# A change to a kernel

A Trainium2 kernel in Tile for eight cores. Each change is traced through the code before it is run; then its result is given, and at the end why.

## The inputs

From the reference program:

~~~python
D_MODEL = 1024
BATCH = 1
SEQ = 2048
DEPTH = 1
EXPAND = 2
D_MIX = EXPAND * D_MODEL
W_CONF = D_MIX // 2
W_HYENA = D_MIX - W_CONF
N_GROUPS_CONF = 8
N_GROUPS_HYENA = 8
CONF_KERNEL = 31
HYENA_ORDER = 2
HYENA_SHORT_KERNEL = 3
FILTER_EMB_DIM = 33
FILTER_ORDER = 64
FILTER_SIN_W = 1.0
DECAY_TARGET = 1e-2
FAST_DECAY_PCT = 0.3
SLOW_DECAY_PCT = 1.5
NORM_EPS = 1e-5
D_IN_PROJ = 3 * W_CONF + (HYENA_ORDER + 1) * W_HYENA + W_HYENA
SPLIT_IDX = [W_CONF, 2 * W_CONF, 3 * W_CONF, 3 * W_CONF + (HYENA_ORDER + 1) * W_HYENA]
kernel_name = "hybrid_conformer_hyena_block"
_first_inputs = setup_float32
_narrow_inputs = setup_float32
~~~

The reference program's inputs, by name, type and shape, before any split over the cores:

~~~text
x: bfloat16 [1, 2048, 1024]
norm_g: bfloat16 [1, 1024]
w_in: bfloat16 [1, 1024, 7168]
conf_dw_w: bfloat16 [1, 31, 1024]
conf_dw_b: bfloat16 [1, 1024]
conf_ln_g: bfloat16 [1, 1024]
conf_ln_b: bfloat16 [1, 1024]
hy_short_w: bfloat16 [1, 3, 3072]
hy_short_b: bfloat16 [1, 3072]
filt_w1: bfloat16 [1, 33, 64]
filt_b1: bfloat16 [1, 64]
filt_freq1: bfloat16 [1, 64]
filt_w2: bfloat16 [1, 64, 64]
filt_b2: bfloat16 [1, 64]
filt_freq2: bfloat16 [1, 64]
filt_w3: bfloat16 [1, 64, 64]
filt_b3: bfloat16 [1, 64]
filt_freq3: bfloat16 [1, 64]
filt_w_out: bfloat16 [1, 64, 2048]
hy_deltas: bfloat16 [1, 2, 1024]
hy_skip: bfloat16 [1, 1024]
hy_norm_g: bfloat16 [1, 1024]
w_out: bfloat16 [1, 2048, 1024]
final_g: bfloat16 [1024]
~~~

## The kernel

This version passes the check below. Lines that stand in the diff are not repeated here, as marked.

~~~python
import numpy as np
# ... lines 2 to 7 stand in the diff
AF = mybir.ActivationFunctionType
NPBF = ml_dtypes.bfloat16
EPS = 1e-5
WIN = 98
NWIN = 21
GROUPS = [list(range(8))]
def input_shard_spec():
    return {}
def _consts():
    b = np.arange(128)
    k1 = np.arange(128)
    th = 2 * np.pi * np.outer(b, k1) / 128
    th16 = 2 * np.pi * np.outer(b, 16 + 32 * k1) / 4096
    C, S, C16, S16 = np.cos(th), np.sin(th), np.cos(th16), np.sin(th16)
    dft = np.stack([C, S, -S, C16, -S16, C16.T, -S16.T], axis=1)
    F1 = np.zeros((128, 16, 2, 128))
    Fi = np.zeros((128, 16, 2, 128))
    a = np.arange(16)
    for g in range(16):
        for bl in range(8):
            for j in range(16):
                ph = 2 * np.pi * ((8 * g + bl) * j / 4096 + a * j / 32)
                F1[bl * 16 + a, g, 0, bl * 16 + j] = np.cos(ph)
                Fi[bl * 16 + j, g, 0, bl * 16 + a] = np.cos(ph) * (1 if j == 0 else 2) / 4096
                if j == 0:
                    F1[bl * 16 + a, g, 1, bl * 16] = (-1.0) ** a
                    Fi[bl * 16, g, 1, bl * 16 + a] = (-1.0) ** a / 4096
                else:
                    F1[bl * 16 + a, g, 1, bl * 16 + j] = -np.sin(ph)
                    Fi[bl * 16 + j, g, 1, bl * 16 + a] = -2 * np.sin(ph) / 4096
    n = np.arange(128)
    kre, kim = np.arange(65), np.arange(1, 64)
    D1 = np.concatenate([np.cos(2 * np.pi * np.outer(n, kre) / 128), -np.sin(2 * np.pi * np.outer(n, kim) / 128)], 1)
    D2 = np.concatenate([-np.sin(2 * np.pi * np.outer(n, kre) / 128), np.cos(2 * np.pi * np.outer(n, kim) / 128)], 1)
    D2[:, 0] = 0
    D2[:, 64] = 0
    ere = np.where((kre == 0) | (kre == 64), 1.0, 2.0)
    i = np.arange(WIN)
    DI = np.concatenate([ere[:, None] * np.cos(2 * np.pi * np.outer(kre, i) / 128), -2 * np.sin(2 * np.pi * np.outer(kim, i) / 128)], 0) * (0.5 / 128)
    jt = np.arange(31)
    GA = np.concatenate([np.cos(2 * np.pi * np.outer(jt, kre) / 128), np.cos(2 * np.pi * np.outer(jt, kim) / 128)], 1)
    GB = np.concatenate([-np.sin(2 * np.pi * np.outer(jt, kre) / 128), np.sin(2 * np.pi * np.outer(jt, kim) / 128)], 1)
    L = 2048
    q = np.arange(128)
    order = np.concatenate([128 * (q % 16) + 8 * g + q // 16 for g in range(16)])
    t = np.linspace(0.0, 1.0, L).astype(np.float32)
    w = (2.0 * np.pi / L) * np.arange(L)
    f = np.linspace(1e-4, 15, 16)
    z = np.concatenate([t[:, None], np.cos(w[:, None] * f), -np.sin(w[:, None] * f)], 1)
    zT = z[order].T.astype(np.float32)
    tn = -t[order].astype(np.float64)
    parts, rest = [], tn
    for _ in range(3):
        p = rest.astype(NPBF)
        parts.append(p)
        rest = rest - p.astype(np.float64)
    tn3 = np.stack(parts)
    eye = np.eye(128)
    center = eye - 1 / 128
    ones = np.full((128, 128), 1 / 128)
    cst = np.concatenate([dft.reshape(128, -1), D1, D2, DI, eye, center, ones], 1)
    return dict(
        F1=F1.reshape(128, -1).astype(NPBF), Fi=Fi.reshape(128, -1).astype(NPBF), cst=cst.astype(NPBF),
        GAB=np.concatenate([GA, GB], 1).astype(NPBF), zT=zT, tn3=tn3.astype(NPBF),
    )
def kernel(tc, ins, outs):
    nc = tc.nc
    out = outs[0]
    cn = {k: nc.inline_tensor(np.ascontiguousarray(v), name="cn_" + k) for k, v in _consts().items()}
    pid = nc.partition_id()
    def ch(n=128):
        return bass.ds(pid * n, n)
    with (
        tc.sbuf_pool(name="cp", bufs=1) as cp,
        tc.sbuf_pool(name="wk", bufs=2) as wk,
        tc.psum_pool(name="pm", bufs=4) as pm,
        tc.psum_pool(name="pf", bufs=4) as pf,
        tc.tile_pool(name="dr", bufs=1, space=bass.MemoryType.DRAM) as dr,
    ):
        def mmt(name="mm"):
            return pm.tile([128, 512], F32, name="mm", tag="mm")
        def fft_t():
            return pf.tile([128, 512], F32, name="ft", tag="ft")
        P0, P1 = "natural_log_exp_and_others", "silu_and_others"
        ph_state = dict(pre=None, ins=[])
        def after(x, y, sync=False):
            cls = mybir.DependencyClass.Sync if sync else mybir.DependencyClass.NoSync
            tc.add_manual_dep(x.ins, y.ins.name, mybir.DependencyInfo(cls, mybir.DependencyReason.DATA), reason="order")
        def act_phase(name):
            p = nc.scalar.preload_act_table_set(name)
            for i in ph_state["ins"]:
                after(p, i)
            if ph_state["pre"] is not None:
                after(p, ph_state["pre"])
            ph_state["pre"], ph_state["ins"] = p, []
        def act(*args, **kw):
            i = nc.scalar.activation(*args, **kw)
            after(i, ph_state["pre"])
            ph_state["ins"].append(i)
            return i
        act_phase(P0)
# ... lines 109 to 114 stand in the diff
        dft = cst[:, 0:896].rearrange("p (m k) -> p m k", m=7)
# ... lines 116 to 123 stand in the diff
        nc.scalar.dma_start(out=adl_b[:], in_=ins["hy_deltas"][:, :, ch()].broadcast_to([3, 2, 128]))
        epst = cp.tile([128, 1], F32, name="epst")
        nc.vector.memset(epst[:], EPS)
        zf = cp.tile([33, 256], F32, name="zf")
        nc.sync.dma_start(out=zf[:], in_=cn["zT"][:, bass.ds(pid * 256, 256)])
        fw_b = cp.tile([64, 192], BF, name="fw_b")
        nc.gpsimd.memset(fw_b[:, 0:64], 0.0)
        fp_b = cp.tile([64, 6], BF, name="fp_b")
        wall = cp.tile([128, 7, 8, 128], BF, name="wall")
        names = ["val", "gate", "cz", "x0", "x1", "v", "hz"]
        def load_w(nm):
            s = names.index(nm)
            return nc.sync.dma_start(
                out=wall[:, s],
                in_=ins["w_in"][0, :, bass.ds(pid * 128 + 1024 * s, 128)].rearrange("(k p) c -> p k c", p=128),
            )
        nc.sync.dma_start(out=fw_b[0:33, 0:64], in_=ins["filt_w1"][0])
        nc.sync.dma_start(out=fp_b[:, 0:1], in_=ins["filt_b1"][0].unsqueeze(1))
        nc.sync.dma_start(out=fp_b[:, 3:4], in_=ins["filt_freq1"][0].unsqueeze(1))
        load_w("v")
        load_w("x1")
        for l in (1, 2):
# ... lines 146 to 158 stand in the diff
                nc.vector.scalar_tensor_tensor(u[:], x_t[i][:, sl], ss[i][:], ngb[:, sl], AL.mult, AL.mult)
                pt = pf.tile([128, 512], BF, name="ftb", tag="ft")
                for k in range(4):
# ... lines 162 to 168 stand in the diff
            for e in range(2):
                g = 2 * gg + e
                nc.tensor.matmul(pe[:, 256 * e:256 * e + 256], lhsT=tn3[:, 128 * g:128 * g + 128], rhs=adl[:], start=True, stop=True)
            act(dc[:, gg], pe[:], AF.Exp)
        act_phase(P1)
        MAG = 1.5 * 2.0 ** 23
# ... lines 175 to 181 stand in the diff
            nc.vector.tensor_scalar(fpl[:, 1:2], fp_b[:, 3 + l:4 + l], 1.0 / (2 * np.pi), None, AL.mult)
            ps = fft_t()
            kk = 33 if l == 0 else 64
            nc.tensor.matmul(ps[:64, :256], lhsT=fw[:kk, :], rhs=prev[:], start=True, stop=True)
            u = wk.tile([64, 256], F32, name="mu", tag="xb")
            nc.vector.tensor_scalar(u[:], ps[:64, :256], fpl[:, 0:1], fpl[:, 1:2], AL.add, AL.mult)
            km = wk.tile([64, 256], F32, name="mk", tag="sq")
            nc.vector.tensor_scalar(km[:], u[:], MAG, None, AL.add)
            r = wk.tile([64, 256], F32, name="mr", tag="rs")
            nc.vector.scalar_tensor_tensor(r[:], km[:], MAG, u[:], AL.subtract, AL.subtract)
            nxt = h3 if l == 2 else wk.tile([64, 256], F32, name="mh", tag="sa")
            act(nxt[:], r[:], AF.Sin, scale=-6.283185)
            prev = nxt
        h3a = cp.tile([64, 8, 256], BF, name="h3a", tag="mixc")
        ua = [[cp.tile([128, 8, 4, 128], BF, name=f"ua{i}{kh}") for kh in range(2)] for i in range(2)]
        trig = {}
        with tc.collective(replica_groups=GROUPS, shared_outs=[h3a[:]] + [ua[i][kh][:] for i in range(2) for kh in range(2)], sems=5) as cc:
            incs = []
            for i in range(2):
                for kh in range(2):
                    incs.append(cc.remote_dma_broadcast_einops(ua[i][kh][:], uT[i][kh][:], remote_sem=cc.sems[2 * i + kh], repeat="R p k t -> S p R k t"))
                    trig[i, kh] = cc.last_trigger
            ih = cc.remote_dma_broadcast_einops(h3a[:], h3[:], remote_sem=cc.sems[4], repeat="R p a -> S p R a")
            for i in range(2):
                for kh in range(2):
                    cc.wait_inc(cc.sems[2 * i + kh], incs[2 * i + kh], acquire=[ua[i][kh][:]])
            cc.wait_inc(cc.sems[4], ih, acquire=[h3a[:]])
        def gated(dma, t):
            after(dma, t, sync=True)
# ... lines 211 to 221 stand in the diff
        gated(nc.sync.dma_start(out=F1[:], in_=cn["F1"][:, :].rearrange("p (g r m) -> p g r m", g=16, r=2)), trig[1, 0])
        for nm in ["val", "gate"]:
            gated(load_w(nm), trig[1, 0])
        gated(nc.sync.dma_start(out=cst[:, :NC1], in_=cn["cst"][:, :NC1]), trig[1, 0])
        cw = cp.tile([31, 128], BF, name="cw")
        gated(nc.sync.dma_start(out=cw[:], in_=ins["conf_dw_w"][0, :, ch()]), trig[1, 1])
        gab = cp.tile([31, 256], BF, name="gab")
# ... lines 229 to 234 stand in the diff
            return pr[:, 3 * j + s:3 * j + s + 1]
        def proj_k(ps, s, i, hh, ks):
            for k in ks:
                nc.tensor.matmul(
                    ps[:], lhsT=wall[:, s, k, :],
                    rhs=ua[i][k // 4][:, 4 * hh:4 * hh + 4, k % 4, :], start=(k == 0), stop=(k == 7),
                )
        def proj_ct(s, i, hh):
            ps = mmt()
            proj_k(ps, s, i, hh, range(8))
            return ps
        class Short:
            def __init__(self, nm, s3, tg):
                self.s, self.s3 = names.index(nm), s3
                self.p = cp.tile([128, 2050], BF, name="p_" + nm, tag="p_" + tg)
                self.h = cp.tile([128, 2048], BF, name="h_" + nm, tag="h_" + tg)
                nc.gpsimd.memset(self.p[:, 0:1], 0.0)
                nc.gpsimd.memset(self.p[:, 2049:2050], 0.0)
            def evac(self, c, ps):
                nc.scalar.activation(self.p[:, 1 + 512 * c:513 + 512 * c], ps[:], AF.Copy)
                nc.scalar.activation(self.h[:, 512 * c:512 * c + 512], ps[:], AF.Identity, scale=sw(1, self.s3), bias=pr[:, 9 + self.s3:10 + self.s3])
            def conv(self, half):
                sl = slice(0, 1023) if half == 0 else slice(1023, 2048)
                p, h = self.p, self.h
                nc.vector.scalar_tensor_tensor(h[:, sl], p[:, sl], sw(0, self.s3), h[:, sl], AL.mult, AL.add)
                nc.vector.scalar_tensor_tensor(h[:, sl], p[:, sl.start + 2:sl.stop + 2], sw(2, self.s3), h[:, sl], AL.mult, AL.add)
        sv, sx1 = Short("v", 2, "v"), Short("x1", 1, "x1")
        for i in range(2):
            tiles = [(q, c, mmt()) for q in (sv, sx1) for c in range(2)]
            for kh in range(2):
                for q, c, ps in tiles:
                    proj_k(ps, q.s, i, c, range(4 * kh, 4 * kh + 4))
            for q, c, ps in tiles:
                q.evac(2 * i + c, ps)
            for q in (sv, sx1):
                q.conv(i)
        z = cp.tile([128, 2048], BF, name="z")
        zo = z[:].rearrange("p (n a) -> p a n", a=16)
# ... lines 273 to 278 stand in the diff
            for e in range(2):
                g = 2 * gg + e
                nc.tensor.matmul(ph[:, 256 * e:256 * e + 256], lhsT=h3a[:, g // 2, 128 * (g % 2):128 * (g % 2) + 128],
                                 rhs=wfo[:].rearrange("f s c -> f (s c)"), start=True, stop=True)
# ... lines 283 to 309 stand in the diff
        def spec_re(ps, A, j0, off, w):
            sl = slice(off, off + w)
            lo = 1 if j0 == 0 else 0
            nc.tensor.matmul(ps[:], lhsT=C, rhs=A[:, 0, j0:j0 + 4, sl], start=True, stop=False)
            nc.tensor.matmul(ps[:, lo * 128:], lhsT=S, rhs=A[:, 1, j0 + lo:j0 + 4, sl], start=False, stop=True)
        def spec_im(ps, A, j0, off, w):
            sl = slice(off, off + w)
# ... lines 317 to 334 stand in the diff
            pt = pf.tile([128, 1024], BF, name="ftb", tag="ft")
            for e in range(8):
                nc.tensor.transpose(pt[:, 128 * e:128 * e + 128], zv[:, 8 * gg + e], ident)
            nc.vector.tensor_copy(zT[:, 8 * gg:8 * gg + 8, :].rearrange("p g c -> p (g c)"), pt[:])
        A2 = cp.tile([128, 2, 16, 128], BF, name="A2", tag="sd")
        A3 = cp.tile([128, 2, 16, 128], BF, name="A3")
        aD = dr.tile([2, 16, 128, 128], BF, name="aD")
        for r in range(2):
            for gg in range(4):
                ps = fft_t()
                for e in range(4):
                    g = 4 * gg + e
                    nc.tensor.matmul(ps[:, 128 * e:128 * e + 128], lhsT=F1[:, g, r, :], rhs=zT[:, g, :], start=True, stop=True)
# ... lines 348 to 353 stand in the diff
        def prod(sl):
            tt = nc.vector.tensor_tensor
            T1, T2 = T12[:, 0, :sl.stop - sl.start], T12[:, 1, :sl.stop - sl.start]
            tt(Yr[:, sl], Xr[:, sl], Kr[:, sl], AL.mult)
            tt(T1, Xi[:, sl], Ki[:, sl], AL.mult)
            tt(Yr[:, sl], Yr[:, sl], T1, AL.subtract)
            tt(Yi[:, sl], Xr[:, sl], Ki[:, sl], AL.mult)
            tt(T2, Xi[:, sl], Kr[:, sl], AL.mult)
            tt(Yi[:, sl], Yi[:, sl], T2, AL.add)
        for j0 in range(0, 16, 4):
            if j0 == 8:
                ps = fft_t()
                nc.tensor.matmul(ps[:, 0:128], lhsT=C16, rhs=A3[:, 1, 0, :], start=True, stop=True)
                nc.tensor.matmul(ps[:, 128:256], lhsT=nS16, rhs=A3[:, 1, 0, :], start=True, stop=True)
                evac(Xr[:, 16, :], ps[:, 0:128])
                evac(Xi[:, 16, :], ps[:, 128:256])
            ps = fft_t()
            spec_re(ps, A3, j0, 0, 128)
            evac(Xr[:, j0:j0 + 4, :].rearrange("p j c -> p (j c)"), ps[:])
            ps = fft_t()
            spec_im(ps, A3, j0, 0, 128)
            evac(Xi[:, j0:j0 + 4, :].rearrange("p j c -> p (j c)"), ps[:])
            if j0 == 4:
                prod(slice(0, 8))
        prod(slice(8, 17))
        B3 = cp.tile([128, 2, 16, 128], BF, name="B3", tag="A3")
        B2 = cp.tile([128, 2, 16, 128], BF, name="B2", tag="sd")
        bD = dr.tile([2, 16, 128, 128], BF, name="bD")
        for j0 in range(0, 16, 4):
            sl = slice(j0, j0 + 4)
            lo = 1 if j0 == 0 else 0
            ps = fft_t()
            nc.tensor.matmul(ps[:], lhsT=C, rhs=Yr[:, sl], start=True, stop=False)
            nc.tensor.matmul(ps[:], lhsT=nS, rhs=Yi[:, sl], start=False, stop=True)
            evac(B3[:, 0, sl].rearrange("p j c -> p (j c)"), ps[:])
            ps = fft_t()
            if lo:
                nc.tensor.matmul(ps[:, 0:128], lhsT=C16T, rhs=Yr[:, 16], start=True, stop=False)
                nc.tensor.matmul(ps[:, 0:128], lhsT=nS16T, rhs=Yi[:, 16], start=False, stop=True)
            sl1 = slice(j0 + lo, j0 + 4)
            nc.tensor.matmul(ps[:, 128 * lo:], lhsT=S, rhs=Yr[:, sl1], start=True, stop=False)
            nc.tensor.matmul(ps[:, 128 * lo:], lhsT=C, rhs=Yi[:, sl1], start=False, stop=True)
            evac(B3[:, 1, sl].rearrange("p j c -> p (j c)"), ps[:])
# ... lines 397 to 435 stand in the diff
        for w0 in range(0, NWIN, 4):
            n = min(4, NWIN - w0)
            for (D, Y, kx) in ((D1, YP, 0), (D2, YQ, 1)):
                ps = fft_t()
                nc.tensor.matmul(ps[:, :128 * n], lhsT=D, rhs=aw[:, w0:w0 + n, :], start=True, stop=True)
# ... lines 441 to 448 stand in the diff
        for w0 in range(0, NWIN, 5):
            n = min(5, NWIN - w0)
            t0 = WIN * w0
            T = min(WIN * n, 2048 - t0)
            chunks.append((t0, T))
            ps = fft_t()
            for e in range(n):
                W = min(WIN, T - WIN * e)
                nc.tensor.matmul(ps[:, WIN * e:WIN * e + W], lhsT=YP[:, w0 + e, :], rhs=DI[:, :W], start=True, stop=False)
                nc.tensor.matmul(ps[:, WIN * e:WIN * e + W], lhsT=YQ[:, w0 + e, :], rhs=DI[:, :W], start=False, stop=True)
            xb = wk.tile([128, 490], BF, name="xb")
            nc.scalar.activation(xb[:, :T], ps[:, :T], AF.Identity, bias=pr[:, 12:13])
            pc = fft_t()
            nc.tensor.matmul(pc[:, :T], lhsT=center, rhs=xb[:, :T], start=True, stop=True)
            sq = wk.tile([128, 490], BF, name="sq")
            nc.scalar.activation(sq[:, :T], pc[:, :T], AF.Square)
            pv = fft_t()
            nc.tensor.matmul(pv[:, :T], lhsT=ones, rhs=sq[:, :T], start=True, stop=True)
            ln = wk.tile([128, 490], F32, name="ln")
            act(ln[:, :T], pv[:, :T], AF.Ln, bias=epst[:])
# ... lines 469 to 500 stand in the diff
        yxv = yx[:].rearrange("p (a g b) -> p g b a", a=16, g=16)
        x0v = hx0[:].rearrange("p (a g b) -> p g b a", a=16, g=16)
        for g in range(16):
            if g % 4 == 0:
                ps = fft_t()
            e = g % 4
            for r in range(2):
                nc.tensor.matmul(ps[:, 128 * e:128 * e + 128], lhsT=B2[:, r, g, :], rhs=Fi[:, g, r, :], start=(r == 0), stop=(r == 1))
            nc.vector.tensor_tensor(yxv[:, g], ps[:, 128 * e:128 * e + 128].rearrange("p (b a) -> p b a", b=8), x0v[:, g], AL.mult)
        for c in range(4):
            sl = slice(512 * c, 512 * c + 512)
            sq = wk.tile([128, 512], BF, name="sqh", tag="sq")
            nc.scalar.activation(sq[:], yx[:, sl], AF.Square)
            pv = fft_t()
            nc.tensor.matmul(pv[:], lhsT=ones, rhs=sq[:], start=True, stop=True)
            ln = wk.tile([128, 512], F32, name="lnh", tag="ln")
            act(ln[:], pv[:], AF.Ln, bias=epst[:])
            rs = wk.tile([128, 512], BF, name="rsh", tag="rs")
            act(rs[:], ln[:], AF.Exp, scale=-0.5)
            gy = wk.tile([128, 512], BF, name="gy", tag="sa")
            nc.vector.tensor_tensor(gy[:], yx[:, sl], ghz[:, sl], AL.mult)
            nc.vector.tensor_tensor(mixh[:, sl], gy[:], rs[:], AL.mult)
        with tc.collective(replica_groups=GROUPS, shared_outs=[mha_t[:]], sems=2) as cc:
            for i in range(2):
                inc = cc.remote_dma_broadcast_einops(mha[i], mixh[:, 1024 * i:1024 * i + 1024], remote_sem=cc.sems[i], rearrange="R p (S t) -> S p R t")
                cc.wait_inc(cc.sems[i], inc, acquire=[mha[i]])
        def halves(t, d, tag):
            return [[cp.tile([128] + d, BF, name=f"{t}{i}{n}", tag=f"{tag}{i}{n}") for n in range(2)] for i in range(2)]
        ob = halves("ob", [512], "uT")
        oa = halves("oa", [8, 512], "ua")
        hs = [cp.tile([128, 1024], F32, name=f"hs{i}", tag=["YQ", "p_x1"][i]) for i in range(2)]
        fs = cp.tile([128, 2, 2], F32, name="fs")
        fr = cp.tile([128, 2], F32, name="fr")
        pso = [[mmt() for n in range(2)] for i in range(2)]
        for h in range(2):
            for i in range(2):
                for n in range(2):
                    src = (mca, mha)[h][i]
                    for k in range(8):
                        nc.tensor.matmul(pso[i][n][:], lhsT=src[:, k, :], rhs=wout[h][:, k, 512 * n:512 * n + 512], start=(h + k == 0), stop=(h + k == 8))
        for i in range(2):
            for n in range(2):
                sl = slice(512 * n, 512 * n + 512)
                nc.vector.tensor_tensor(hs[i][:, sl], pso[i][n][:], x_t[i][:, sl], AL.add)
                junk = wk.tile([128, 512], BF, name="junk", tag="ln")
                nc.scalar.activation(junk[:], hs[i][:, sl], AF.Square, accum_out=fs[:, i, n:n + 1])
                nc.vector.tensor_tensor(hs[i][:, sl], hs[i][:, sl], fgb[:, sl], AL.mult)
            nc.vector.tensor_tensor(fr[:, i:i + 1], fs[:, i, 0:1], fs[:, i, 1:2], AL.add)
            act(fr[:, i:i + 1], fr[:, i:i + 1], AF.Ln, scale=1.0 / 1024, bias=epst[:])
# ... lines 550 to 560 stand in the diff
~~~

## The check

Each version is built for the chip and then run in the instruction-level simulator with its race detector on. The run must end, and the outputs must be finite and agree with the reference within bounds. A version can fail by a data race, a semaphore race, a deadlock, NaN or inf, wrong values, a read of memory that it has not written, or a refusal by the build. The simulator fills memory that was never written with NaN and refuses most reads of bytes that still belong to an earlier tile. Tile gives a tile its slot at its first write; tiles of one tag take their slots in the order in which the code first writes them, while other ready work may be reordered; a deadlock over slots is found when the kernel is built. The race detector takes semaphore waits and drains, with what follows from them, as order. Queue order serves between TensorE's matmuls and transposes, except in the row-tile case below; on another engine it does not order a compute instruction's write after an earlier compute instruction's read, whatever the distance. It also counts as data races, when nothing orders them, two engines on one PSUM bank and 32-partition quadrant, reads included; two matmuls from different row tiles of one tiling mode into one bank and quadrant; and two Pool instructions in which different Q7 cores both read or both write the same 16 partitions, the cores being counted from each operand's start partition. A wait on an engine's compute instruction covers its earlier compute instructions. Most reads of SBUF or PSUM bytes last written under another tensor's name are refused, padding included.

## Change 1, to the kernel above

~~~diff
--- before.py
+++ after.py
@@ -2,6 +2,7 @@
 import ml_dtypes
 import concourse.bass as bass
 from concourse import mybir
+from concourse.libnrt import PhysicalAddress, get_dma_mask_from_physical, logical_to_physical_core_id
 BF = mybir.dt.bfloat16
 F32 = mybir.dt.float32
 AL = mybir.AluOpType
@@ -109,6 +110,8 @@
         x_t = [cp.tile([128, 1024], BF, name=f"x{i}") for i in range(2)]
         for i in range(2):
             nc.sync.dma_start(out=x_t[i][:], in_=ins["x"][0, bass.ds(pid * 128 + 1024 * i, 128), :])
+        ngb = cp.tile([128, 1024], BF, name="ngb")
+        nc.sync.dma_start(out=ngb[:], in_=ins["norm_g"][0:1, :].broadcast_to([128, 1024]))
         NC1 = 7 * 128 + 256 + WIN
         cst = cp.tile([128, NC1 + 384], BF, name="cst")
         nc.sync.dma_start(out=cst[:, NC1:], in_=cn["cst"][:, NC1:])
@@ -116,8 +119,6 @@
         D1, D2 = cst[:, 896:1024], cst[:, 1024:1152]
         DI = cst[:, 1152:1152 + WIN]
         ident, center, ones = (cst[:, NC1 + 128 * m:NC1 + 128 * m + 128] for m in range(3))
-        ngb = cp.tile([128, 1024], BF, name="ngb")
-        nc.scalar.dma_start(out=ngb[:], in_=ins["norm_g"][0:1, :].broadcast_to([128, 1024]))
         tn3 = cp.tile([3, 2048], BF, name="tn3")
         nc.scalar.dma_start(out=tn3[:], in_=cn["tn3"][:, :])
         adl_b = cp.tile([3, 2, 128], BF, name="adl_b")
@@ -146,13 +147,21 @@
             nc.sync.dma_start(out=fw_b[:, 64 * l:64 * l + 64], in_=ins[f"filt_w{l + 1}"][0])
             nc.sync.dma_start(out=fp_b[:, l:l + 1], in_=ins[f"filt_b{l + 1}"][0].unsqueeze(1))
             nc.sync.dma_start(out=fp_b[:, 3 + l:4 + l], in_=ins[f"filt_freq{l + 1}"][0].unsqueeze(1))
+        pb = cp.tile([128, 16], BF, name="pb")
+        nc.sync.dma_start(out=pb[:, 0:9], in_=ins["hy_short_w"][0].rearrange("j (s c) -> j s c", s=3)[:, :, ch()].rearrange("j s c -> c (j s)"))
+        nc.sync.dma_start(out=pb[:, 9:12], in_=ins["hy_short_b"][0].rearrange("(s c) -> s c", s=3)[:, ch()].rearrange("s c -> c s"))
+        for i, nm in enumerate(["conf_dw_b", "conf_ln_g", "conf_ln_b", "hy_norm_g"]):
+            nc.sync.dma_start(out=pb[:, 12 + i:13 + i], in_=ins[nm][0, ch()].unsqueeze(1))
         uT = [[cp.tile([128, 4, 128], BF, name=f"uT{i}{kh}") for kh in range(2)] for i in range(2)]
         ss = [cp.tile([128, 1], F32, name=f"ss{i}") for i in range(2)]
+        last = None
         for i in range(2):
             junk = wk.tile([128, 1024], BF, name="junk", tag="ln")
-            nc.scalar.activation(junk[:], x_t[i][:], AF.Square, accum_out=ss[i][:])
+            sq_i = nc.scalar.activation(junk[:], x_t[i][:], AF.Square, accum_out=ss[i][:])
+            if last is not None:
+                after(sq_i, last)
             act(ss[i][:], ss[i][:], AF.Ln, scale=1.0 / 1024, bias=epst[:])
-            act(ss[i][:], ss[i][:], AF.Exp, scale=-0.5)
+            last = act(ss[i][:], ss[i][:], AF.Exp, scale=-0.5)
             for kh in range(2):
                 u = wk.tile([128, 512], BF, name="un")
                 sl = slice(512 * kh, 512 * kh + 512)
@@ -162,7 +171,7 @@
                     nc.tensor.transpose(pt[:, 128 * k:128 * k + 128], u[:, 128 * k:128 * k + 128], ident)
                 nc.vector.tensor_copy(uT[i][kh][:].rearrange("p k t -> p (k t)"), pt[:])
         adl = cp.tile([3, 256], BF, name="adl")
-        act(adl[:], adl_b[:].rearrange("p s c -> p (s c)"), AF.Abs)
+        after(act(adl[:], adl_b[:].rearrange("p s c -> p (s c)"), AF.Abs), last)
         dc = cp.tile([128, 8, 512], F32, name="dc", tag="big")
         for gg in range(8):
             pe = fft_t()
@@ -175,7 +184,7 @@
         h3 = cp.tile([64, 256], BF, name="h3")
         prev = zf
         for l in range(3):
-            fw = wk.tile([64, 64], F32, name="fw")
+            fw = wk.tile([64, 64], F32, name="fw", bufs=1)
             nc.gpsimd.tensor_copy(fw[:], fw_b[:, 64 * l:64 * l + 64])
             fpl = wk.tile([64, 2], F32, name="fpl")
             nc.vector.tensor_copy(fpl[:, 0:1], fp_b[:, l:l + 1])
@@ -211,11 +220,6 @@
             return dma
         wfo = cp.tile([64, 2, 128], BF, name="wfo")
         gated(nc.sync.dma_start(out=wfo[:], in_=ins["filt_w_out"][0].rearrange("f (s c) -> f s c", s=2)[:, :, ch()]), trig[0, 1])
-        pb = cp.tile([128, 16], BF, name="pb")
-        gated(nc.sync.dma_start(out=pb[:, 0:9], in_=ins["hy_short_w"][0].rearrange("j (s c) -> j s c", s=3)[:, :, ch()].rearrange("j s c -> c (j s)")), trig[0, 1])
-        nc.sync.dma_start(out=pb[:, 9:12], in_=ins["hy_short_b"][0].rearrange("(s c) -> s c", s=3)[:, ch()].rearrange("s c -> c s"))
-        for i, nm in enumerate(["conf_dw_b", "conf_ln_g", "conf_ln_b", "hy_norm_g"]):
-            nc.sync.dma_start(out=pb[:, 12 + i:13 + i], in_=ins[nm][0, ch()].unsqueeze(1))
         skip = cp.tile([1, 128], BF, name="skip")
         gated(nc.sync.dma_start(out=skip[:], in_=ins["hy_skip"][0:1, ch()]), trig[0, 1])
         F1 = cp.tile([128, 16, 2, 128], BF, name="F1")
@@ -229,6 +233,10 @@
         gated(nc.sync.dma_start(out=gab[:], in_=cn["GAB"][:, :]), trig[1, 1])
         for nm in ["cz", "x0", "hz"]:
             gated(load_w(nm), trig[1, 1])
+        wout = [cp.tile([128, 8, 1024], BF, name="wout0"), None]
+        def load_wout(i):
+            return nc.sync.dma_start(out=wout[i][:], in_=ins["w_out"][0, 1024 * i:1024 * i + 1024, :].rearrange("(k p) n -> p k n", p=128))
+        gated(load_wout(0), trig[1, 1])
         pr = cp.tile([128, 16], F32, name="pr")
         nc.vector.tensor_copy(pr[:], pb[:])
         def sw(j, s):
@@ -273,6 +281,13 @@
         hvv, hxv = (q.h[:].rearrange("p (a n) -> p a n", a=16) for q in (sv, sx1))
         nc.vector.tensor_tensor(zo[:, 0:7], hvv[:, 0:7], hxv[:, 0:7], AL.mult)
         nc.vector.tensor_tensor(zo[:, 7:16], hvv[:, 7:16], hxv[:, 7:16], AL.mult)
+        cnt = [0]
+        def evac(dst, src):
+            cnt[0] += 1
+            if cnt[0] % 2:
+                nc.scalar.activation(dst, src, AF.Copy)
+            else:
+                nc.vector.tensor_copy(dst, src)
         sd = cp.tile([128, 16, 2, 128], BF, name="sd")
         for gg in range(8):
             ph = fft_t()
@@ -283,27 +298,8 @@
             hd = wk.tile([128, 2, 2, 128], BF, name="hd")
             nc.vector.tensor_tensor(hd[:].rearrange("p a s c -> p (a s c)"), ph[:], dc[:, gg], AL.mult)
             nc.gpsimd.tensor_tensor(sd[:, 2 * gg:2 * gg + 2, 0, :], hd[:, :, 0, :], hd[:, :, 1, :], AL.add)
-            nc.gpsimd.tensor_tensor(sd[:, 2 * gg:2 * gg + 2, 1, :], hd[:, :, 0, :], hd[:, :, 1, :], AL.subtract)
+            nc.vector.tensor_tensor(sd[:, 2 * gg:2 * gg + 2, 1, :], hd[:, :, 0, :], hd[:, :, 1, :], AL.subtract)
         nc.vector.tensor_tensor(sd[0:1, 0, 0, :], sd[0:1, 0, 0, :], skip[:], AL.add)
-        cnt = [0]
-        def evac(dst, src):
-            cnt[0] += 1
-            if cnt[0] % 2:
-                nc.scalar.activation(dst, src, AF.Copy)
-            else:
-                nc.vector.tensor_copy(dst, src)
-        fA3 = cp.tile([128, 2, 16, 256], BF, name="fA3", tag="big")
-        fD = dr.tile([2, 16, 128, 256], BF, name="fD")
-        for r in range(2):
-            for gg in range(8):
-                ps = fft_t()
-                for e in range(2):
-                    g = 2 * gg + e
-                    nc.tensor.matmul(ps[:, 256 * e:256 * e + 256], lhsT=F1[:, g, r, :], rhs=sd[:, g].rearrange("p s c -> p (s c)"), start=True, stop=True)
-                fa = wk.tile([128, 2, 256], BF, name="fa", bufs=3)
-                evac(fa[:].rearrange("p g c -> p (g c)"), ps[:])
-                nc.sync.dma_start(out=fD[r, 2 * gg:2 * gg + 2].rearrange("g p c -> p g c"), in_=fa[:])
-            nc.sync.dma_start(out=fA3[:, r], in_=fD[r].rearrange("g (b j) c -> (g b) (j c)", b=8).rearrange("b (j c) -> b j c", j=16))
         C, S, nS, C16, nS16, C16T, nS16T = (dft[:, m, :] for m in range(7))
         Kr = cp.tile([128, 17, 128], BF, name="Kr")
         Ki = cp.tile([128, 17, 128], BF, name="Ki")
@@ -317,18 +313,6 @@
             lo = 1 if j0 == 0 else 0
             nc.tensor.matmul(ps[:], lhsT=nS, rhs=A[:, 0, j0:j0 + 4, sl], start=True, stop=False)
             nc.tensor.matmul(ps[:, lo * 128:], lhsT=C, rhs=A[:, 1, j0 + lo:j0 + 4, sl], start=False, stop=True)
-        for j0 in range(0, 16, 4):
-            ps = fft_t()
-            spec_re(ps, fA3, j0, 0, 128)
-            evac(Kr[:, j0:j0 + 4, :].rearrange("p j c -> p (j c)"), ps[:])
-            ps = fft_t()
-            spec_im(ps, fA3, j0, 128, 128)
-            evac(Ki[:, j0:j0 + 4, :].rearrange("p j c -> p (j c)"), ps[:])
-        ps = fft_t()
-        nc.tensor.matmul(ps[:, 0:128], lhsT=C16, rhs=fA3[:, 1, 0, 0:128], start=True, stop=True)
-        nc.tensor.matmul(ps[:, 128:256], lhsT=nS16, rhs=fA3[:, 1, 0, 128:256], start=True, stop=True)
-        evac(Kr[:, 16, :], ps[:, 0:128])
-        evac(Ki[:, 16, :], ps[:, 128:256])
         zT = cp.tile([128, 16, 128], BF, name="zT")
         zv = z[:].rearrange("p (g m) -> p g m", g=16)
         for gg in range(2):
@@ -348,6 +332,51 @@
                 evac(A2[:, r, 4 * gg:4 * gg + 4, :].rearrange("p g c -> p (g c)"), ps[:])
             nc.sync.dma_start(out=aD[r].rearrange("g p c -> p g c"), in_=A2[:, r])
             nc.sync.dma_start(out=A3[:, r], in_=aD[r].rearrange("g (b j) c -> (g b) (j c)", b=8).rearrange("b (j c) -> b j c", j=16))
+        fA3 = cp.tile([128, 2, 16, 256], BF, name="fA3", tag="big")
+        fD = dr.tile([2, 16, 128, 256], BF, name="fD")
+        for r in range(2):
+            for gg in range(8):
+                if gg % 2 == 0:
+                    fa = wk.tile([128, 4, 256], BF, name="fa")
+                ps = fft_t()
+                for e in range(2):
+                    g = 2 * gg + e
+                    nc.tensor.matmul(ps[:, 256 * e:256 * e + 256], lhsT=F1[:, g, r, :], rhs=sd[:, g].rearrange("p s c -> p (s c)"), start=True, stop=True)
+                e0 = 2 * (gg % 2)
+                evac(fa[:, e0:e0 + 2].rearrange("p g c -> p (g c)"), ps[:])
+                if gg % 2:
+                    nc.gpsimd.dma_start(out=fD[r, 2 * gg - 2:2 * gg + 2].rearrange("g p c -> p g c"), in_=fa[:])
+            nc.gpsimd.dma_start(out=fA3[:, r], in_=fD[r].rearrange("g (b j) c -> (g b) (j c)", b=8).rearrange("b (j c) -> b j c", j=16))
+        aT = cp.tile([128, 16, 128], BF, name="aT", tag="p_v")
+        cD = dr.tile([15 + 2048 + 25, 128], BF, name="cD")
+        zr = cp.tile([25, 128], BF, name="zr")
+        nc.gpsimd.memset(zr[:], 0.0)
+        nc.gpsimd.dma_start(out=cD[0:15, :], in_=zr[0:15, :])
+        nc.gpsimd.dma_start(out=cD[2063:2088, :], in_=zr[:])
+        for i in range(2):
+            for h2 in range(4):
+                ps = mmt()
+                for e in range(2):
+                    R = 2 * h2 + e
+                    for k in range(8):
+                        nc.tensor.matmul(ps[:, 256 * e:256 * e + 256], lhsT=ua[i][k // 4][:, R, k % 4, :], rhs=wall[:, 0:2, k, :], start=(k == 0), stop=(k == 7))
+                pv = ps[:].rearrange("p (e s c) -> p e s c", e=2, s=2)
+                th = wk.tile([128, 2, 128], BF, name="th")
+                act(th[:], pv[:, :, 1, :], AF.Tanh, scale=0.5)
+                nc.vector.scalar_tensor_tensor(aT[:, 8 * i + 2 * h2:8 * i + 2 * h2 + 2, :], th[:], 1.0, pv[:, :, 0, :], AL.add, AL.mult)
+            nc.gpsimd.dma_start(out=cD[15 + 1024 * i:15 + 1024 * i + 1024, :].rearrange("(e p) c -> p e c", p=128), in_=aT[:, 8 * i:8 * i + 8])
+        for j0 in range(0, 16, 4):
+            ps = fft_t()
+            spec_re(ps, fA3, j0, 0, 128)
+            evac(Kr[:, j0:j0 + 4, :].rearrange("p j c -> p (j c)"), ps[:])
+            ps = fft_t()
+            spec_im(ps, fA3, j0, 128, 128)
+            evac(Ki[:, j0:j0 + 4, :].rearrange("p j c -> p (j c)"), ps[:])
+        ps = fft_t()
+        nc.tensor.matmul(ps[:, 0:128], lhsT=C16, rhs=fA3[:, 1, 0, 0:128], start=True, stop=True)
+        nc.tensor.matmul(ps[:, 128:256], lhsT=nS16, rhs=fA3[:, 1, 0, 128:256], start=True, stop=True)
+        evac(Kr[:, 16, :], ps[:, 0:128])
+        evac(Ki[:, 16, :], ps[:, 128:256])
         XY = cp.tile([128, 4, 17, 128], BF, name="XY", tag="big")
         Xr, Xi, Yr, Yi = (XY[:, m] for m in range(4))
         T12 = cp.tile([128, 2, 9, 128], BF, name="T12", tag="T12")
@@ -397,39 +426,24 @@
         for r in range(2):
             nc.sync.dma_start(out=bD[r].rearrange("g (b j) c -> (g b) (j c)", b=8).rearrange("b (j c) -> b j c", j=16), in_=B3[:, r])
             nc.sync.dma_start(out=B2[:, r], in_=bD[r].rearrange("g p c -> p g c"))
-        aT = cp.tile([128, 16, 128], BF, name="aT", tag="p_v")
-        cD = dr.tile([15 + 2048 + 25, 128], BF, name="cD")
-        zr = cp.tile([25, 128], BF, name="zr")
-        nc.gpsimd.memset(zr[:], 0.0)
-        nc.sync.dma_start(out=cD[0:15, :], in_=zr[0:15, :])
-        nc.sync.dma_start(out=cD[2063:2088, :], in_=zr[:])
-        for i in range(2):
-            for h2 in range(4):
-                ps = mmt()
-                for e in range(2):
-                    R = 2 * h2 + e
-                    for k in range(8):
-                        nc.tensor.matmul(ps[:, 256 * e:256 * e + 256], lhsT=ua[i][k // 4][:, R, k % 4, :], rhs=wall[:, 0:2, k, :], start=(k == 0), stop=(k == 7))
-                pv = ps[:].rearrange("p (e s c) -> p e s c", e=2, s=2)
-                th = wk.tile([128, 2, 128], BF, name="th")
-                act(th[:], pv[:, :, 1, :], AF.Tanh, scale=0.5)
-                nc.vector.scalar_tensor_tensor(aT[:, 8 * i + 2 * h2:8 * i + 2 * h2 + 2, :], th[:], 1.0, pv[:, :, 0, :], AL.add, AL.mult)
-            nc.sync.dma_start(out=cD[15 + 1024 * i:15 + 1024 * i + 1024, :].rearrange("(e p) c -> p e c", p=128), in_=aT[:, 8 * i:8 * i + 8])
+        Fi = cp.tile([128, 16, 2, 128], BF, name="Fi", tag="F1")
+        nc.sync.dma_start(out=Fi[:], in_=cn["Fi"][:, :].rearrange("p (g r m) -> p g r m", g=16, r=2))
+        fgb = cp.tile([128, 1024], BF, name="fgb", tag="ngb")
+        nc.sync.dma_start(out=fgb[:], in_=ins["final_g"][:].unsqueeze(0).broadcast_to([128, 1024]))
         aw = cp.tile([128, NWIN, 128], BF, name="aw")
         for w0, w1 in ((0, 10), (10, NWIN)):
             base = cD[WIN * w0:WIN * w0 + 128, :]
             src = bass.AP(tensor=base.tensor, offset=base.offset, ap=[[128, 128], [128 * WIN, w1 - w0], [1, 128]])
-            nc.sync.dma_start(out=aw[:, w0:w1], in_=src)
+            nc.gpsimd.dma_start(out=aw[:, w0:w1], in_=src)
         KA = cp.tile([128, 2, 128], BF, name="KA")
         ps = fft_t()
         nc.tensor.matmul(ps[:, 0:128], lhsT=gab[:, 0:128], rhs=cw[:], start=True, stop=True)
         nc.tensor.matmul(ps[:, 128:256], lhsT=gab[:, 128:256], rhs=cw[:], start=True, stop=True)
         evac(KA[:].rearrange("p s c -> p (s c)"), ps[:, 0:256])
-        def silu_proj(nm, tag):
+        def raw_proj(nm, tag):
             t = cp.tile([128, 2048], BF, name="s_" + nm, tag=tag)
             for c in range(4):
-                ps = proj_ct(names.index(nm), c // 2, c % 2)
-                act(t[:, 512 * c:512 * c + 512], ps[:], AF.Silu)
+                evac(t[:, 512 * c:512 * c + 512], proj_ct(names.index(nm), c // 2, c % 2)[:])
             return t
         YP = cp.tile([128, NWIN, 128], BF, name="YP", tag="p_x1")
         YQ = cp.tile([128, NWIN, 128], BF, name="YQ")
@@ -441,8 +455,6 @@
                 nc.vector.tensor_tensor(Y[:, w0:w0 + n, :], ps[:, :128 * n].rearrange("p (w c) -> p w c", w=n),
                                         KA[:, kx, :].unsqueeze(1).broadcast_to([128, n, 128]), AL.mult)
         mixc = cp.tile([128, 2048], BF, name="mixc", tag="mixc")
-        s_cz = silu_proj("cz", "zT")
-        ghz = silu_proj("hz", "tn3")
         yn = cp.tile([128, 2048], BF, name="yn")
         act_phase(P0)
         chunks = []
@@ -469,32 +481,31 @@
             rs = wk.tile([128, 490], BF, name="rs")
             act(rs[:, :T], ln[:, :T], AF.Exp, scale=-0.5)
             nc.vector.tensor_tensor(yn[:, t0:t0 + T], pc[:, :T], rs[:, :T], AL.mult)
-        act_phase(P1)
-        for t0, T in chunks:
-            sa = wk.tile([128, 490], BF, name="sa")
-            act(sa[:, :T], yn[:, t0:t0 + T], AF.Silu, scale=pr[:, 13:14], bias=pr[:, 14:15])
-            nc.vector.tensor_tensor(mixc[:, t0:t0 + T], sa[:, :T], s_cz[:, t0:t0 + T], AL.mult)
-        act_phase(P0)
-        mca = [cp.tile([128, 8, 128], BF, name=f"mca{i}") for i in range(2)]
-        mha_t = cp.tile([128, 2, 8, 128], BF, name="mha", tag="T12")
-        mha = [mha_t[:, i] for i in range(2)]
-        with tc.collective(replica_groups=GROUPS, shared_outs=[t[:] for t in mca], sems=2) as cc:
-            for i in range(2):
-                inc = cc.remote_dma_broadcast_einops(mca[i][:], mixc[:, 1024 * i:1024 * i + 1024], remote_sem=cc.sems[i], rearrange="R p (S t) -> S p R t")
-                cc.wait_inc(cc.sems[i], inc, acquire=[mca[i][:]])
-        Fi = cp.tile([128, 16, 2, 128], BF, name="Fi", tag="F1")
-        nc.sync.dma_start(out=Fi[:], in_=cn["Fi"][:, :].rearrange("p (g r m) -> p g r m", g=16, r=2))
-        wout = [cp.tile([128, 8, 1024], BF, name=f"wout{i}", tag=["woc", "big"][i]) for i in range(2)]
-        for i in range(2):
-            nc.sync.dma_start(out=wout[i][:], in_=ins["w_out"][0, 1024 * i:1024 * i + 1024, :].rearrange("(k p) n -> p k n", p=128))
-        fgb = cp.tile([128, 1024], BF, name="fgb", tag="ngb")
-        nc.sync.dma_start(out=fgb[:], in_=ins["final_g"][:].unsqueeze(0).broadcast_to([128, 1024]))
+        s_cz = raw_proj("cz", "zT")
         sx0 = Short("x0", 0, "v")
         for c in range(4):
             sx0.evac(c, proj_ct(sx0.s, c // 2, c % 2))
         for c in range(2):
             sx0.conv(c)
         hx0 = sx0.h
+        ghz = raw_proj("hz", "tn3")
+        act_phase(P1)
+        act(s_cz[:], s_cz[:], AF.Silu)
+        for t0, T in chunks:
+            sa = wk.tile([128, 490], BF, name="sa")
+            act(sa[:, :T], yn[:, t0:t0 + T], AF.Silu, scale=pr[:, 13:14], bias=pr[:, 14:15])
+            nc.vector.tensor_tensor(mixc[:, t0:t0 + T], sa[:, :T], s_cz[:, t0:t0 + T], AL.mult)
+        act(ghz[:], ghz[:], AF.Silu)
+        act_phase(P0)
+        mca = [cp.tile([128, 8, 128], BF, name=f"mca{i}") for i in range(2)]
+        mha_t = cp.tile([128, 2, 8, 128], BF, name="mha", tag="T12")
+        mha = [mha_t[:, i] for i in range(2)]
+        with tc.collective(replica_groups=GROUPS, shared_outs=[t[:] for t in mca], sems=2) as cc:
+            for i in range(2):
+                inc = cc.remote_dma_broadcast_einops(mca[i][:], mixc[:, 1024 * i:1024 * i + 1024], remote_sem=cc.sems[i], rearrange="R p (S t) -> S p R t")
+                cc.wait_inc(cc.sems[i], inc, acquire=[mca[i][:]])
+        wout[1] = cp.tile([128, 8, 1024], BF, name="wout1", tag="big")
+        load_wout(1)
         nc.vector.tensor_scalar(ghz[:], ghz[:], pr[:, 15:16], None, AL.mult)
         mixh = cp.tile([128, 2048], BF, name="mixh", tag="h_x1")
         yx = cp.tile([128, 2048], BF, name="yx", tag="z")
@@ -550,11 +561,25 @@
             act(fr[:, i:i + 1], fr[:, i:i + 1], AF.Exp, scale=-0.5)
             for n in range(2):
                 nc.vector.tensor_scalar(ob[i][n][:], hs[i][:, 512 * n:512 * n + 512], fr[:, i:i + 1], None, AL.mult)
-        with tc.collective(replica_groups=GROUPS, shared_outs=[oa[i][n][:] for i in range(2) for n in range(2)], sems=4) as cc:
+        with tc.collective(replica_groups=GROUPS, shared_outs=[oa[i][n][:] for i in range(2) for n in range(2)], sems=2) as cc:
+            for i in range(2):
+                for arm in tc.SwitchCoreId([mybir.EngineType.Pool], n=512):
+                    me = arm.logical % 8
+                    node = arm.node_id_4
+                    to = PhysicalAddress.from_phys(logical_to_physical_core_id(arm.logical - me, node), node_id=node)
+                    def engines(r):
+                        src = logical_to_physical_core_id(arm.logical - me + r, node)
+                        return get_dma_mask_from_physical(src, to.phys)
+                    if me == 0:
+                        cc.wait_entry_barrier(synchronizes=[oa[i][0][:], oa[i][1][:]])
+                        total = sum(2 * bin(engines(r)).count("1") for r in range(1, 8))
+                        cc.wait_inc(cc.sems[i], total, acquire=[oa[i][0][:], oa[i][1][:]])
+                    else:
+                        for n in range(2):
+                            cc.remote_dma(oa[i][n][:, me, :], ob[i][n][:], remote_sem=cc.sems[i], pid=to.pnc, routing_id=to.rid, dma_engine_mask=engines(me))
+        with tc.If(pid == 0):
             for i in range(2):
                 for n in range(2):
-                    inc = cc.remote_dma_broadcast_einops(oa[i][n][:], ob[i][n][:], remote_sem=cc.sems[2 * i + n], repeat="R p d -> S p R d")
-                    cc.wait_inc(cc.sems[2 * i + n], inc, acquire=[oa[i][n][:]])
-        for i in range(2):
-            for n in range(2):
-                nc.sync.dma_start(out=out[0, 1024 * i:1024 * i + 1024, 512 * n:512 * n + 512].rearrange("(r p) d -> p r d", p=128), in_=oa[i][n][:])
+                    cols = slice(512 * n, 512 * n + 512)
+                    nc.sync.dma_start(out=out[0, 1024 * i:1024 * i + 128, cols], in_=ob[i][n][:])
+                    nc.sync.dma_start(out=out[0, 1024 * i + 128:1024 * i + 1024, cols].rearrange("(r p) d -> p r d", p=128), in_=oa[i][n][:, 1:8, :])
~~~

### Trace

1. Hunks in order.
 - Imports: address helpers.
 - `ngb` moves up and to the sync queue.
 - `pb` and its six loads move ahead of `uT`, ungated.
 - `after(...)` edges order the two `Square`s and the `Abs` behind `last`.
 - `fw` gets `bufs=1`.
 - `wout0` loads early; `wout[1]` stays in tag "big".
 - `evac` is defined before `sd`; one `sd` half moves from Pool to VectorE.
 - The `fA3` block (F1 matmuls on `sd`, `fa`, `fD`) moves below the `A2`/`A3` block, with `fa` as `[128, 4, 256]` and Pool DMAs.
 - The `aT`/`cD` block moves ahead of the Kr/Ki spectra, and `aw` goes to the Pool queue.
 - `Fi` and `fgb` load earlier.
 - `silu_proj` becomes `raw_proj` with in-place `Silu`; `sx0` moves ahead of `act_phase(P1)`.
 - The last collective becomes a gather to core 0 with a store under `tc.If(pid == 0)`.

2. `ngb` and `pb`. `ngb` is still written before `scalar_tensor_tensor(u[:], ...)`. Columns 0:9, 9:12 and 12..15 of `pb` are written, 16 in all, before `tensor_copy(pr[:], pb[:])`. Dropping the gate removes an order edge but leaves the read-after-write edge on `pb`. Closed.

3. The ordering edges. For i=0 `last` is None. For i=1 the Square follows the Exp of i=0, and the `Abs` follows the Exp of i=1. All point backwards in code, so no cycle arises from them.

4. `fw` with one buffer. For l=1, 2 the copy into `fw` waits for the previous l's matmul. The chain through `prev` is serial already, so only overlap is lost.

5. `sd` split over Pool and VectorE. Both read `hd` and write disjoint halves `[..., 0, :]` and `[..., 1, :]`. All operands are SBUF, so Pool and VectorE are both legal. The skip add reads `sd[0:1, 0, 0, :]` after both. Closed.

6. The moved `fA3` block. Which tags do its operands live in? `sd = cp.tile([128, 16, 2, 128], BF, name="sd")` carries no tag, so its tag is "sd". In unchanged code, `A2 = cp.tile([128, 2, 16, 128], BF, name="A2", tag="sd")`. The pool is `cp` with `bufs=1`, so there is one slot of 16*2*128*2 = 8192 bytes for `sd`, `A2` and later `B2`.
 In the old order the readers of `sd` were `rhs=sd[:, g]...` in the `fA3` block, all ahead of A2's first write. The slot was then free when `evac(A2[:, r, 4 * gg:...], ps[:])` came.
 In the new order the A2 loop comes first and the `fA3` loop with `rhs=sd[:, g].rearrange("p s c -> p (s c)")` follows. A2's first write therefore needs the slot of `sd`, whose release depends on matmuls written later in the code.

7. Could the scheduler escape by running the `fA3` matmuls ahead of the A2 evacuations? Those matmuls write `ps = fft_t()`, tag "ft", pool `pf` with `bufs=4`. Tiles of one tag are first written in code order. By hand:
 - Before the A2 loop, the filter loop's `ph` tiles and the two `ftb` tiles of zT are written and evacuated, into `hd` and `zT`. They free their slots.
 - A2 loop r=0: gg=0, 1, 2, 3 take four ft tiles, each filled by four matmuls from `F1` and `zT`. Each waits for an `evac` into `A2[:, 0, ...]`, and A2 has no slot. All four ft slots are held.
 - A2 loop r=1, gg=0: the fifth ft tile cannot be first written, since none of the four is released.
 - fA3 loop r=0, gg=0: its ft tile is the ninth in order, behind the four of r=1. Its matmul, the first reader of `sd` there, cannot start.
 The cycle: A2's slot waits for release of `sd`; release of `sd` waits for the sixteen fA3 groups; the first of them waits for an ft slot; the ft slots wait for evacuations into A2. Reordering other ready work does not break it, because the ft order is fixed and only four of eight A2 tiles fit.

8. Does another tile relieve it? The `fA3` tile is in "big" after `dc`, whose last read is the `hd` product, so that slot frees normally. `fa` in `wk` is freed by its DMA. `mm` tiles for the `aT` block are a separate pool, but nothing there reads or releases `sd`. Whether lines not printed retag `sd` is settled: its allocation line stands in the diff without a tag. The cycle holds.

9. Space. `fa` goes from 3 x 1024 to 2 x 2048 bytes, `fw` loses one 256-byte buffer, and `wout0` is 16384 bytes in place of the same-sized "woc" tile. Growth is under 1 KiB; the total is not summed here.

10. Other tags. `aT` takes "p_v" after `sv.conv`; `sx0` takes it after the `aT` stores. `Fi` takes "F1" after both F1 loops. `s_cz` takes "zT" after its matmuls. `XY` takes "big" after the Kr/Ki reads of `fA3`, which now precede it. None of these inverts its order. All stand behind step 7 in any case.

11. Final gather. `oa[i][n][:, 0, :]` is unwritten by the sends, and core 0 reads only `1:8` plus `ob`, so coverage is right. The seven senders make two sends per i, and `total` sums twice the mask bits for r=1..7. Only the `me == 0` arm calls `wait_entry_barrier`; how the builder holds the senders back is not shown and the Trainium skill does not say. This is left open and weighs little.

12. Weighing. Certain on every schedule: A2 wants the single "sd" slot while `sd` still has later readers, and those readers queue behind A2's own PSUM tiles. A deadlock over slots is met while the kernel is built, before any value, race or memory fault could appear. The open point about the final barrier would come later. The forecast is a deadlock.

Verdict before the run: it deadlocks (chance of passing: 3 in 100).

### Result

The version deadlocked.

~~~text
concourse.bass_interp.DeadlockException: Deadlock detected!
Tile Fi_943 (needed by I-944, InstDMACopy from kernel.py::430) is waiting for a slot of tag 'F1' of pool 'cp' (bufs=1); all of that tag's slots are held by F1_303.
Tile A2_507 (needed by I-515, InstActivation from kernel.py::288) is waiting for a slot of tag 'sd' of pool 'cp' (bufs=1); all of that tag's slots are held by sd_426.
Tile ft_536 (needed by I-537, InstMatmult from kernel.py::331) is waiting for a slot of tag 'ft' (without tag= or offset=, a tile's tag is its name) of pool 'pf' (bufs=4); all of that tag's slots are held by ft_510, ft_516, ft_522, ft_528.
Tile s_cz_1108 (needed by I-1118, InstTensorCopy from kernel.py::290) is waiting for a slot of tag 'zT' of pool 'cp' (bufs=1); all of that tag's slots are held by zT_486.
Tile mm_1153 (needed by I-1154, InstMatmult from kernel.py::246) is waiting for a slot of tag 'mm' (without tag= or offset=, a tile's tag is its name) of pool 'pm' (bufs=4); all of that tag's slots are held by mm_1109, mm_1119, mm_1129, mm_1139.
If the tiles on a line above must be live at the same time, raise bufs= for their tag or give some of them another tag.
Core 0, ins I-534, InstDMACopy from kernel.py::333 deadlocked waiting for instruction I-521, InstTensorCopy from kernel.py::290 to complete in instruction I-534
Core 0, ins I-534, InstDMACopy from kernel.py::333 deadlocked waiting for instruction I-527, InstActivation from kernel.py::288 to complete in instruction I-534
Core 0, ins I-534, InstDMACopy from kernel.py::333 deadlocked waiting for instruction I-533, InstTensorCopy from kernel.py::290 to complete in instruction I-534
Core 0, ins I-534, InstDMACopy from kernel.py::333 deadlocked waiting for instruction I-515, InstActivation from kernel.py::288 to complete in instruction I-534
Core 0, ins I-535, InstDMACopy from kernel.py::334 deadlocked waiting for instruction I-534, InstDMACopy from kernel.py::333 to complete in instruction I-535
[cut]
~~~

## Trying a fix

Steps 6 and 7 found it. A2_507 waits for sd_426's slot of tag 'sd'; ft_510 to ft_528 are the four r=0 tiles, ft_536 the fifth. The Fi_943, s_cz_1108 and mm_1153 lines follow downstream. A2 needs another slot; 'big' is free between dc and fA3. The message is cut.

~~~diff
--- before.py
+++ after.py
@@ -321,5 +321,5 @@
                 nc.tensor.transpose(pt[:, 128 * e:128 * e + 128], zv[:, 8 * gg + e], ident)
             nc.vector.tensor_copy(zT[:, 8 * gg:8 * gg + 8, :].rearrange("p g c -> p (g c)"), pt[:])
-        A2 = cp.tile([128, 2, 16, 128], BF, name="A2", tag="sd")
+        A2 = cp.tile([128, 2, 16, 128], BF, name="A2", tag="big")
         A3 = cp.tile([128, 2, 16, 128], BF, name="A3")
         aD = dr.tile([2, 16, 128, 128], BF, name="aD")
~~~

Tag "big" is now first written as dc, A2, fA3, XY, wout1. The hd products end dc ahead of A2, and the aD stores end A2 ahead of fA3's loads, so sd can stay live. A2's 8192 bytes fit in XY's 17408, so the nearly full SBUF does not grow; a separate slot would add 8192. B2 still follows sd. The hidden risk is the final gather, with its entry barrier and announced counts. Chance of passing: 84 in 100.

The patched version passed the check.

The run confirms that the slot cycle is gone and that the values and the final gather pass; the patched version was not run on a chip. The patch cures the fault for the check and keeps every moved block. What it gives up, against a slot of its own for A2, is an overlap: A2's first write now waits for the last read of `dc`, and the first load of `fA3` waits for both `aD` stores of A2.

## Why change 1 failed

The deciding rule comes from the check's text: a tile gets its slot at its first write, and tiles of one tag are first written in code order. A single slot can therefore pass from one tile to the next only if no reader of the first needs a buffer that can come free only after the second's first write. Before the change, the `fA3` loop stood ahead of the A2 loop, so `sd` had no reader left when A2 was written.

On a chip. The build stops while the instructions are being ordered, so no program exists and nothing reaches a chip.

The trace in hindsight. The forecast before the run was right, and steps 6 and 7 decided it. Step 1 puts both `Square`s behind `last`; only the second has that edge, as step 3 says. The count that the first `fA3` tile is the ninth holds, counted from A2's first. Step 10 holds: none of the tags that it lists inverts its order. Step 9 counted only the growth and left the total unsummed, though its listed sums recount correctly. Step 11's doubt about the entry barrier was not settled by the deadlock, but the patched version leaves that collective unchanged and passes the check.

To carry over. When a block that reads a tile is moved below another tile of the same single-slot tag, check that every reader of the first can still run before the second's first write, including the PSUM tiles those readers need in code order.
